# A change to a kernel

A Trainium2 kernel in Tile. Each change is traced through the code before it is run; then its result is given, and at the end why.

## The inputs

From the reference program:

~~~python
D_MODEL = 1024
BATCH = 1
SEQ = 1024
DEPTH = 2
DEC_BATCH = 8
DEC_SEQ = 8
PAST_LEN = 512
PAGE_SIZE = 128
N_META = 16
N_A_LAYERS = DEPTH // 2
N_B_LAYERS = DEPTH - N_A_LAYERS
H_A = 8
DK_A = D_MODEL // (2 * H_A)
DV_A = D_MODEL // H_A
CHUNK_A = 64
GATE_CAP = 15.0
H_B = 16
DH_B = D_MODEL // H_B
Q_BLOCK = 128
D_FF = -(-8 * D_MODEL // (3 * 256)) * 256
EPS = 1e-6
kernel_name = 'fox_mlstm_yoco_step'
_drawn_inputs = setup_inputs
def setup_inputs(seed: int = 0) -> dict:
    key = jax.random.key(seed)
    ks = jax.random.split(key, 32)
    f32 = jnp.float32
    n_pages = PAST_LEN // PAGE_SIZE
    n_phys = (DEC_BATCH * n_pages * 5) // 4
    HK, HV, HD = H_A * DK_A, H_A * DV_A, H_B * DH_B
    def nrm(k, shape, scale=1.0):
        return jax.random.normal(k, shape, f32) * scale
    def gain(k, shape):
        return 1.0 + 0.05 * jax.random.normal(k, shape, f32)
    page_table = jax.random.permutation(ks[8], n_phys)[:DEC_BATCH * n_pages].reshape(DEC_BATCH, n_pages).astype(jnp.int32)
    return {
        'x_prompt': nrm(ks[0], (BATCH, SEQ, D_MODEL)),
        'x_sample': nrm(ks[1], (DEC_BATCH, DEC_SEQ, D_MODEL)),
        'state_C': nrm(ks[2], (N_A_LAYERS, DEC_BATCH, H_A, DK_A, DV_A), 0.5),
        'state_n': nrm(ks[3], (N_A_LAYERS, DEC_BATCH, H_A, DK_A), 0.5),
        'state_m': nrm(ks[4], (N_A_LAYERS, DEC_BATCH, H_A)),
        'cache_k': nrm(ks[5], (n_phys, PAGE_SIZE, H_B, DH_B)),
        'cache_v': nrm(ks[6], (n_phys, PAGE_SIZE, H_B, DH_B)),
        'cache_logf': jax.nn.log_sigmoid(3.0 + nrm(ks[7], (n_phys, PAGE_SIZE, H_B))),
        'page_table': page_table,
        'meta_tokens': nrm(ks[9], (N_META, D_MODEL)),
        'norm_a': gain(ks[10], (N_A_LAYERS, D_MODEL)),
        'w_in_a': nrm(ks[11], (N_A_LAYERS, D_MODEL, 2 * HK + 2 * HV + 2 * H_A), D_MODEL ** -0.5),
        'b_ig_a': nrm(ks[12], (N_A_LAYERS, H_A), 0.5),
        'b_fg_a': 3.0 + nrm(ks[13], (N_A_LAYERS, H_A), 0.5),
        'mh_norm_a': gain(ks[14], (N_A_LAYERS, H_A, DV_A)),
        'w_out_a': nrm(ks[15], (N_A_LAYERS, HV, D_MODEL), HV ** -0.5),
        'norm_kv': gain(ks[16], (D_MODEL,)),
        'w_kvf': nrm(ks[17], (D_MODEL, 2 * HD + H_B), D_MODEL ** -0.5),
        'b_fg_b': 3.0 + nrm(ks[18], (H_B,), 0.5),
        'k_norm_b': gain(ks[19], (DH_B,)),
        'norm_b': gain(ks[20], (N_B_LAYERS, D_MODEL)),
        'w_qo_b': nrm(ks[21], (N_B_LAYERS, D_MODEL, HD + D_MODEL), D_MODEL ** -0.5),
        'q_norm_b': gain(ks[22], (N_B_LAYERS, DH_B)),
        'w_out_b': nrm(ks[23], (N_B_LAYERS, HD, D_MODEL), HD ** -0.5),
        'norm_ffn': gain(ks[24], (DEPTH, D_MODEL)),
        'w_gate_up': nrm(ks[25], (DEPTH, D_MODEL, 2 * D_FF), D_MODEL ** -0.5),
        'w_down': nrm(ks[26], (DEPTH, D_FF, D_MODEL), D_FF ** -0.5),
        'norm_final': gain(ks[27], (D_MODEL,)),
    }
def setup_inputs(seed=0):
    import zlib
    import numpy as np
    out = dict(_drawn_inputs(seed))
    spreads = {}
    factors = {'cache_logf': 2.945, 'norm_b': 8.0, 'q_norm_b': 8.0}
    for name, (base, spread) in spreads.items():
        noise = np.random.default_rng([zlib.crc32(name.encode()), seed]).standard_normal(out[name].shape)
        drawn = base * np.exp(spread * noise) if base else spread * noise
        out[name] = __import__('jax').numpy.asarray(drawn.astype(out[name].dtype))
    for name, factor in factors.items():
        out[name] = (out[name] * factor).astype(out[name].dtype)
    return out
~~~

## The kernel

This version passes the check below. Parts that the changes do not touch are left out, as marked.

~~~python
from contextlib import ExitStack
import concourse.bass as bass
import concourse.tile as tile
from concourse import mybir
from concourse.masks import make_identity
F32 = mybir.dt.float32
F32R = mybir.dt.float32r
I32 = mybir.dt.int32
AF = mybir.ActivationFunctionType
ALU = mybir.AluOpType
AX = mybir.AxisListType
PSUM = bass.MemoryType.PSUM
DRAM = bass.MemoryType.DRAM
P = 128
D = 1024
KT = D // P
NB, NQ = 8, 8
NS = NB * NQ
NM = 16
SEQ = 1024
T0 = NS + NM
T = T0 + SEQ
NP = NM + SEQ
TT = [(0, T0)] + [(T0 + P * i, T0 + P * (i + 1)) for i in range(SEQ // P)]
NT = len(TT)
GRP = [(0, 1, 2), (3, 4, 5), (6, 7, 8)]
TS = [(TT[g[0]][0], TT[g[-1]][1]) for g in GRP]
SL = max(b - a for a, b in TS)
HA, DK, DV = 8, 64, 128
HB, DH = 16, 64
DFF = 2816
NF = DFF // P
PAGE, NPG = 128, 4
PAST = PAGE * NPG
EPS = 1e-6
CAP = 15.0
# ... lines 37 to 42 stand in the diff
        self.n = 0
    def pool(self, name, bufs=1, **kw):
        if kw.get("space") is not DRAM:
            kw.setdefault("reuse_waits", "tile")
        return self.tc.tile_pool(name=name, bufs=bufs, **kw)
    def uid(self, s):
        self.n += 1
        return f"{s}_{self.n}"
    def mm3(self, ps, sh, sl, mh, ml, first, last):
        mm = self.nc.tensor.matmul
        mm(ps, sh, mh, start=first, stop=False)
        mm(ps, sh, ml, start=False, stop=False)
        mm(ps, sl, mh, start=False, stop=last)
    def consts(self):
        nc, I = self.nc, self.I
        c = self.ctx.enter_context(self.pool("const"))
        self.dram = self.ctx.enter_context(self.tc.tile_pool(name="scr", bufs=1, space=DRAM))
# ... lines 60 to 62 left out
        self.ones = c.tile([P, P], F32, name="ones")
        nc.vector.memset(self.ones, 1.0)
        self.eps = c.tile([P, 1], F32, name="eps")
        nc.vector.memset(self.eps, EPS)
        self.gain = c.tile([P, NG], F32, name="gain")
# ... lines 68 to 84 left out
    def load_w(self, pieces, g=None, nk=KT, keep=None):
        nc = self.nc
        n = sum(p.shape[1] for p in pieces)
        new = lambda pool, nm, dt, bufs: pool.tile([P, max(nk * n, self.wmin)], dt, name=self.uid(nm), tag=nm, bufs=bufs)[
            :, : nk * n].rearrange("p (k n) -> p k n", k=nk)
        if self.slots:
            x = self.slot
            cut = lambda t: t[:, : nk * n].rearrange("p (k n) -> p k n", k=nk)
            raw = cut(self.slots[x % 2])
            self.slot += 1
        else:
            raw = new(self.wp, "wraw", F32, self.wbufs[0])
        if self.slots and not keep:
            hi, lo = (cut(self.slots[y]) for y in (2 + x % 4, 6 + x % 4))
        else:
            pool, bufs = (keep, 1) if keep else (self.wp, self.wbufs[1])
            hi, lo = (new(pool, nm, F32R, bufs) for nm in ("whi", "wlo"))
        o = 0
        for p in pieces:
            w = p.shape[1]
            nc.sync.dma_start(raw[:, :, o : o + w], p.rearrange("(k p) n -> p k n", p=P))
            o += w
        if g is None:
            self.split(raw, hi, lo)
        else:
            for k in range(nk):
                gk = self.gain[:, g + k : g + k + 1]
                nc.scalar.activation(hi[:, k], raw[:, k], AF.Copy, scale=gk)
                nc.vector.scalar_tensor_tensor(out=lo[:, k], in0=raw[:, k], scalar=gk, in1=hi[:, k].bitcast(F32),
                                               op0=ALU.mult, op1=ALU.subtract)
        return hi, lo
    def split(self, src, hi, lo):
        self.nc.scalar.copy(hi, src)
        self.nc.vector.tensor_tensor(out=lo, in0=src, in1=hi.bitcast(F32), op=ALU.subtract)
# ... lines 119 to 134 left out
    def new_x(self, t):
        n = TS[t][1] - TS[t][0]
        self.X[t] = tuple(
            self.xp.tile([P, KT, n], F32R, name=self.uid(f"x{t}{s}"), tag=f"x{t}{s}") for s in "hl"
        )
        return self.X[t]
    def x_tile(self, i, k):
# ... lines 142 to 144 left out
        xh, xl = self.X[t]
        return xh[:, k, a:b], xl[:, k, a:b]
    def fm_cols(self, ps, wh, wl, t):
        xh, xl = self.X[t]
        for k in range(KT):
            self.mm3(ps, wh[:, k, :], wl[:, k, :], xh[:, k, :], xl[:, k, :], k == 0, k == KT - 1)
    def tm_proj(self, pieces, g, pp, tag, bufs, evac, then=None):
# ... lines 152 to 156 left out
        for i, (t0, t1) in enumerate(TT):
            m = t1 - t0
            ps = pp.tile([P, 512], F32, name=self.uid("tmps"), tag=tag, bufs=bufs)
            for k in range(KT):
                wh, wl = halves[k // 4]
                xh, xl = self.x_tile(i, k)
                self.mm3(ps[:m, :n], xh, xl, wh[:, k % 4, :], wl[:, k % 4, :], k == 0, k == KT - 1)
# ... lines 164 to 166 left out
    def add_sq(self, H, t, m, sp, x):
        nc = self.nc
        t0, t1 = TS[t]
        n = t1 - t0
        if x == 0:
            self.sums[t] = sp.tile([P, SL], F32, name=self.uid("ns"), tag="ns", bufs=2)
            nc.scalar.activation(self.sums[t][:, :n], H[t][:, m], AF.Square)
            return
        sq = sp.tile([P, SL], F32, name=self.uid("nq"), tag="nq", bufs=2)[:, :n]
# ... lines 176 to 182 stand in the diff
        ps = pp.tile([P, 512], F32, name=self.uid("nps"), tag="n")
        nc.tensor.matmul(ps[:, :n], self.ones, self.sums[t][:, :n], start=True, stop=True)
        r = sp.tile([P, SL], F32, name=self.uid("nr"), tag="nr")[:, :n]
        nc.scalar.activation(r, ps[:, :n], AF.Sqrt, scale=1.0 / D, bias=self.eps)
        for i in GRP[t]:
            yield
# ... lines 189 to 197 stand in the diff
                for k in range(2):
                    nc.vector.scalar_tensor_tensor(
                        out=y[:, k], in0=H[t][:, 2 * z + k], scalar=self.gain[:, g + 2 * z + k : g + 2 * z + k + 1],
                        in1=r, op0=ALU.mult, op1=ALU.mult)
            nc.scalar.copy(xh[:, ks, :], y)
            yield
            nc.vector.tensor_tensor(out=xl[:, ks, :], in0=y, in1=xh[:, ks, :].bitcast(F32), op=ALU.subtract)
    def run(self):
        nc, tc, I, O, ctx = self.nc, self.tc, self.I, self.O, self.ctx
        self.consts()
        self.hD = self.dram.tile([P, KT, T], F32, name="hD")
        self.X = {}
        self.wmin = 0
        self.slots = None
        cy, cb = ExitStack(), ExitStack()
        with ExitStack() as c1:
            self.xp = c1.enter_context(self.pool("x"))
            with ExitStack() as c2:
                vp = c2.enter_context(self.pool("vH"))
                vt = [vp.tile([P, 3 * HA * (DV + 1)], F32, name=f"vA{t}") for t in range(3)]
                heads = self.phase_a(vt)
                H = [v[:, : KT * (t1 - t0)].rearrange("p (k n) -> p k n", k=KT) for v, (t0, t1) in zip(vt, TS)]
                self.mlp(H, I["w_out_a"][0], 0, heads, cb)
            ys = cy.enter_context(self.pool("yS")).tile([P, KT, T0], F32, name="yS")
            self.phase_b(ys, cy.enter_context(self.pool("wg7")), cb)
            self.attend_prompt(ys)
            cy.close()
            hp = c1.enter_context(self.pool("H"))
            H = [hp.tile([P, KT, t1 - t0], F32, name=f"Ht{t}") for t, (t0, t1) in enumerate(TS)]
            self.mlp(H, I["w_out_b"][0], 1)
# ... lines 228 to 235 stand in the diff
            wp = cw.enter_context(self.pool(self.uid("slots"), side="right"))
            self.slot = 0
# ... lines 238 to 243 stand in the diff
                load = lambda e, t: e.dma_start(H[t], self.hD[:, :, TS[t][0] : TS[t][1]])
                ws = []
                for m in range(KT):
                    cut = lambda a: a[:, : KT * P].rearrange("p (k n) -> p k n", k=KT)
                    if cb:
                        raw = wp.tile([P, KT, P], F32, name=self.uid("woraw"), tag="raw", bufs=1) if m < 4 else cut(slots[m % 2])
                    else:
                        raw = cut(slots[1 - m % 2])
                    nc.sync.dma_start(raw, w[:, m * P : (m + 1) * P].rearrange("(k p) n -> p k n", p=P))
                    if (m < 4) == bool(cb):
                        both = wp.tile([P, 2, KT, P], F32R, name=self.uid("wo2"), tag="both", bufs=4)
                        ws.append((both[:, 0], both[:, 1]))
                    else:
                        ws.append((cut(slots[2 + m % 4]), cut(slots[6 + m % 4])))
                    self.split(raw, *ws[m])
                    t = m // 3
                    if m in (1, 4, 7) and (t == 0 or not heads):
                        load(nc.gpsimd if heads else nc.sync, t)
                def unit(t, m, x):
                    n = TS[t][1] - TS[t][0]
                    ps = pp.tile([P, 512], F32, name=self.uid("pops"), tag="po")
# ... lines 265 to 271 stand in the diff
                    for x in range(3):
                        unit(0, x, x)
                        for _ in range(2):
                            gate(1)
                    while gate(1):
                        pass
                    load(nc.gpsimd, 1)
                    H2 = [2]
                    for t, m in ((0, 3), (1, 0), (1, 1), (0, 4), (1, 2), (0, 5), (1, 3), (0, 6), (1, 4), (0, 7), (1, 5),
                                 (1, 6), (1, 7)):
                        unit(t, m, m)
                        if not gate(2) and H2:
                            load(nc.gpsimd, H2.pop())
                    run = (x for t in range(2) for x in norm(t))
                else:
                    for m in range(KT):
                        unit(0, m, m)
                    run = norm(0)
                    for m in range(KT):
                        unit(1, m, m)
                        next(run, None)
# ... lines 293 to 318 stand in the diff
        return f
    return deco
@_add(Net)
def load_x(self):
    nc, I = self.nc, self.I
    with self.pool("lx", bufs=2) as lp, self.pool("lxp", bufs=2, space=PSUM) as pp:
        gr = lp.tile([P, D], F32, name="gr", bufs=1)
        nc.scalar.dma_start(gr, I["norm_a"][0].partition_broadcast(P))
        for i, (t0, t1) in enumerate(TT):
            n = t1 - t0
            if i % 3 == 0:
                self.new_x(i // 3)
            xin = lp.tile([P, D], F32, name="xin", bufs=3)
# ... lines 332 to 336 left out
            xn = lp.tile([P, D], F32, name="xn")
# ... lines 338 to 344 left out
            for g in range(2):
                ks = slice(4 * g, 4 * g + 4)
# ... lines 347 to 351 left out
                xh, xl = self.X[i // 3]
# ... lines 353 to 361 left out
    nc, I, O = self.nc, self.I, self.O
# ... lines 363 to 373 left out
        self.fin = (tm, den, ssq)
# ... lines 375 to 392 left out
        pp = c3.enter_context(self.pool("ppA", bufs=2, space=PSUM))
# ... lines 394 to 432 left out
        def heads(gp, pp, tag="gh", op=None):
# ... lines 434 to 454 left out
    nc, I = self.nc, self.I
# ... lines 456 to 468 left out
        on = sp.tile([P, PAST], F32, name="cso")
        ps = pp.tile([P, 512], F32, name="csps")
        for n in range(NPG):
            nc.tensor.transpose(ps[:, n * P : n * P + P], lp[:, n].rearrange("p b h -> p (b h)"), self.ident)
        nc.scalar.activation(lt, ps, AF.Copy, scale=-1.0)
# ... lines 474 to 480 left out
    nc, I, O = self.nc, self.I, self.O
    tm, den, ssq = self.fin
    if True:
        bias = kp.tile([P, 16], F32, name="gbias")
# ... lines 485 to 593 left out
    nc, I, O = self.nc, self.I, self.O
# ... lines 595 to 597 left out
        for _ in range(n):
            next(fill, None)
    C = [kp.tile([P, 4, DV + 1], F32, name=f"C{a}") for a in range(3)]
    E = mybir.EngineType
# ... lines 602 to 606 left out
        load = lambda i: self.chunk_load(i, sets[i % 3], *args)
# ... lines 608 to 663 left out
    ps = pp.tile([P, P], F32, name="nnp", tag="cps")
# ... lines 665 to 671 left out
def chunk_load(self, i, rp, pp, kp, C, v, qkD, eD, wD, tm, eb=None):
    nc = self.nc
    t0, t1 = TT[i]
# ... lines 675 to 685 left out
    return dict(qk=qk, eb=eb, qw=qw, kw=kw)
@_add(Net)
def first_load(self, R, sp):
    nc, I = self.nc, self.I
# ... lines 690 to 703 left out
    ps = pp.tile([P, 512], F32, name="n0p", tag="sps")
# ... lines 705 to 753 left out
        ps = pp.tile([P, 2, DV + 1], F32, name=f"cp{i}{z}", tag="cps")
# ... lines 755 to 766 left out
def chunk_out(self, i, R, rp, pp, kp, C, v, qkD, eD, wD, tm, den, ssq, f, sp=None, exp=None):
# ... lines 768 to 770 left out
    at, qw = R["eb"], R["qw"]
    W = 96
    nps = []
    def done(ps, g, hs):
        hx = slice(hs[0], hs[0] + 3, 2)
        nc.vector.tensor_copy(den[:L, i, hx], ps[:L, :, DV])
        if i == 0:
            y = R["y"][g]
            nc.scalar.copy(y[:L], ps[:L, :, :DV])
            nps.append((y, hx))
        else:
            nc.scalar.copy(v(i)[:L, hx, :DV], ps[:L, :, :DV])
    new = lambda g: pp.tile([P, 2, DV + 1], F32, name=f"nps{i}{g}", tag="nps")
# ... lines 784 to 856 left out
    ps = pp.tile([P, P], F32, name="nnp", tag="cps")
# ... lines 858 to 864 left out
def norm_heads(self, t, v, rp):
# ... lines 866 to 875 left out
    nc.scalar.activation(f, f, AF.Sqrt, scale=1.0 / DV, bias=self.eps)
    yield
    nc.vector.reciprocal(f, f)
    nc.vector.tensor_tensor(out=f, in0=f, in1=rd, op=ALU.mult)
    for x, i in enumerate(GRP[t]):
        L = TT[i][1] - TT[i][0]
        nc.vector.tensor_tensor(
            out=v(i)[:L, :, :DV], in0=v(i)[:L, :, :DV], in1=f[:L, x, :].unsqueeze(2).broadcast_to([L, HA, DV]),
            op=ALU.mult)
        yield
@_add(Net)
def gate_head(self, t, h, v, og, gp, pp, tag):
    nc = self.nc
    yh, yl = self.X[t] if h else self.new_x(t)
    g0, g1 = TS[t]
    n = g1 - g0
    ps = pp.tile([P, 512], F32, name=self.uid("ghps"), tag=tag)
    for i in GRP[t]:
        t0, t1 = TT[i]
        nc.tensor.transpose(ps[:, t0 - g0 : t1 - g0], v(i)[: t1 - t0, h, :DV], self.ident[: t1 - t0, : t1 - t0])
    y = gp.tile([P, SL], F32, name=self.uid("yg"), tag="yg", bufs=3)
    nc.vector.scalar_tensor_tensor(out=y[:, :n], in0=ps[:, :n], scalar=self.gain[:, G_MH + h : G_MH + h + 1],
# ... lines 898 to 974 stand in the diff
    self.nc.scalar.dma_start(g, self.I["norm_final"].partition_broadcast(P))
    return g
@_add(Net)
def final(self, H, t, gr, sp, pools):
    nc, O = self.nc, self.O
    pp, pn = pools
    s0 = TS[t][0]
    ss = pn.tile([P, 512], F32, name=self.uid("fss"), tag="n")
    r = sp.tile([P, 3], F32, name=self.uid("fr"), tag="fr", bufs=2)
# ... lines 984 to 994 stand in the diff
            if (x, g) == (0, 1):
                for y, _, a, b in tiles:
                    nc.tensor.matmul(ss[: b - a, y : y + 1], self.sums[t][:, a - s0 : b - s0], self.ones[:, 0:1],
                                     start=True, stop=True)
                    nc.scalar.activation(r[: b - a, y : y + 1], ss[: b - a, y : y + 1], AF.Sqrt, scale=1.0 / D,
                                         bias=self.eps[: b - a])
                nc.vector.reciprocal(r, r)
            if x == 0 and g == 0:
                continue
            for xx, gg in (((0, 0), (0, 1)) if x == 0 else ((x, g),)):
# ... lines 1005 to 1017 stand in the diff
    self.value_scratch()
# ... lines 1019 to 1028 stand in the diff
                self.mm3(ps[:m, :256], xh, xl, wh[:, k % 4, :], wl[:, k % 4, :], k == 0, k == KT - 1)
            nc.scalar.copy(vs[:m, x], ps[:m, :256])
            for _ in norm:
                pass
        self.value_rows(vs, 3 * t, slice(0, 256))
@_add(Net)
def value_scratch(self):
    scr = lambda n, s: self.dram.tile(s, F32, name=n)
    self.vD = scr("vD", [NP, D])
    self.vsD = scr("vsD", [NS, D])
@_add(Net)
def value_rows(self, t, i0, cs):
    O = self.O
    n = t.shape[1]
    flat = lambda a: a.rearrange("t h d -> t (h d)")
    for po, so in ((flat(O["p_v"][0]), flat(O["s_v"].rearrange("b t h d -> (b t) h d"))), (self.vD, self.vsD)):
# ... lines 1045 to 1051 left out
def phase_b(self, ys, w7, cb):
    nc, I, O = self.nc, self.I, self.O
# ... lines 1054 to 1062 left out
    with self.pool("fb", bufs=2) as fp, self.pool("fbp", bufs=2, space=PSUM) as pp:
# ... lines 1064 to 1076 left out
        flat = lambda a: a.rearrange("t h d -> t (h d)")
# ... lines 1078 to 1096 left out
                raw = fp.tile([P, NT, 256], F32, name=self.uid("raw"), tag="raw")
                nc.gpsimd.memset(raw[NS:, 0, :], 0.0)
                ss = fp.tile([P, NT, 4], F32, name=self.uid("ss"), tag="ss")
# ... lines 1100 to 1146 left out
        w0 = gate(0)
        n = TS[0][1]
        ps = pp.tile([P, 512], F32, name="og0ps", tag="b", bufs=4)
# ... lines 1150 to 1174 left out
        with self.tc.manual_schedule(engines={mybir.EngineType.PE}):
# ... lines 1176 to 1179 left out
    self.slots = None
@_add(Net)
def forget(self, lf):
    nc, I, O = self.nc, self.I, self.O
# ... lines 1184 to 1200 left out
        on = fp.tile([HB, NP], F32, name="onB")
# ... lines 1202 to 1205 left out
        ps = pp.tile([P, 8, HB], F32, name="fgcq", tag="fg")
# ... lines 1207 to 1210 left out
def softmax_rows(self, pool, s, n, mx, cq, tag, bufs=3, divide=True):
# ... lines 1212 to 1223 left out
    nc, I, O = self.nc, self.I, self.O
# ... lines 1225 to 1228 left out
    on = sp.tile([P, NQ], F32, name="cson")
# ... lines 1230 to 1290 left out
    nc, I, O = self.nc, self.I, self.O
# ... lines 1292 to 1301 left out
        for _ in range(n):
            next(fill, None)
    def load(b):
        if b:
            self.load_page(sk, b)
        nck = s2.tile([P, PAST], F32, name=f"nck{b}", tag="nck")
        (nc.sync if b else nc.scalar).dma_start(nck, self.csE[b])
        vp = []
        for n in range(NPG):
            p = s2.tile([P, D], F32, name=f"vp{b}{n}", tag="vp", bufs=6)
            nc.sync.dma_start(p, I["cache_v"][bass.DynSlice(self.pages[b * NPG + n], 1)].rearrange(
                "a p h d -> (a p) (h d)"))
            vp.append(p)
        Q = qb[b % 2]
        for z in range(2):
            r = slice(z * 64, z * 64 + 64)
            for u in range(2):
                c = (2 * u + z) * NQ
                nc.vector.tensor_copy(Q[r, u::2, c : c + NQ], qt[r, u::2, b * NQ : (b + 1) * NQ])
        rows[b] = dict(kp=self.page.pop(b), vp=vp, nck=nck, Q=Q)
# ... lines 1322 to 1332 left out
            R["ps"] = pp.tile([P, PAST], F32, name=f"sps{b}", tag="s", bufs=1)
        for u in range(2):
            for c in range(4):
                nc.tensor.matmul(R["ps"][32 * c : 32 * c + 32, n * PAGE : (n + 1) * PAGE], R["Q"][:, 2 * c + u, :],
                                 R["kT", n][:, 2 * c + u, :], start=(u == 0), stop=(u == 1))
# ... lines 1338 to 1340 left out
        pn = R["pn"] = pp.tile([P, 512], F32, name=f"spn{b}", tag="sn", bufs=1)
# ... lines 1342 to 1346 left out
        nc.vector.tensor_tensor_reduce(out=s[:, :PAST], in0=R["ps"], in1=R["nck"], scale=1.0, scalar=NEG, op0=ALU.add,
                                       op1=ALU.max, accum_out=mx[:, 0:1])
# ... lines 1349 to 1353 left out
        s, pn = R["s"], R["pn"]
        pt = R["pt"] = s2.tile([P, 5, P], F32, name=f"ptS{b}", tag="ptS", bufs=1)
        ps = pp.tile([P, 4, P], F32, name=f"ptp{b}", tag="kt")
# ... lines 1357 to 1361 left out
    def product(b):
        R = rows[b]
        pt = R["pt"]
        po = R["po"] = pp.tile([P, 512], F32, name=f"po{b}", tag="po", bufs=1)
        for n in range(NPG + 1):
            for c in range(4):
                src, m = (R["vp"][n], P) if n < NPG else (vn, NS)
                nc.tensor.matmul(po[32 * c : 32 * c + 32, :256], pt[:m, n, 32 * c : 32 * c + 32],
                                 src[:, 256 * c : 256 * c + 256], start=(n == 0), stop=(n == NPG))
        od = s2.tile([P, 4, DH], F32, name=f"od{b}", tag="od", bufs=1)
        nc.vector.scalar_tensor_tensor(out=od, in0=po[:, :256].rearrange("p (x d) -> p x d", x=4), scalar=R["r"],
                                       in1=dm, op0=ALU.mult, op1=ALU.mult)
        o1 = R["o1"] = s2.tile([P, DH], F32, name=f"o1{b}", tag="o1", bufs=1)
        nc.vector.tensor_reduce(out=o1, in_=od.rearrange("p x d -> p d x"), op=ALU.add, axis=AX.X)
# ... lines 1376 to 1429 left out
        nm = sp.tile([P, NM], F32, name=f"nm{g}")
# ... lines 1431 to 1442 left out
        pn = pp.tile([P, 512], F32, name=f"mps{g}", tag="sn", bufs=1)
# ... lines 1444 to 1462 left out
    for _ in fill:
# ... lines 1464 to 1500 left out
        def place_k(hp, nm=None):
# ... lines 1502 to 1528 left out
        first, firstc, firsts = {}, {}, {}
# ... lines 1530 to 1532 left out
        first[1], firstc[1] = place_k(1), place_c(1)
# ... lines 1534 to 1541 left out
        first[0] = [place_k(0, "qh")]
# ... lines 1543 to 1577 left out
                    ps = [pp.tile([P, 512], F32, name=f"sp{hp}_{qb}_{c}_{z}", tag="sp", bufs=3) for z in range(2)]
# ... lines 1579 to 1693 left out
        E = mybir.EngineType
        with tc.manual_schedule(engines={E.PE, E.DVE, E.Activation, E.Pool}):
# ... lines 1696 to 1759 left out
    arrays, I, O = {}, {}, {}
# ... lines 1761 to 1763 left out
        I[name] = nc.dram_tensor(f"in_{name}", a.shape, _mybir.dt.from_np(a.dtype), kind="ExternalInput").ap()
# ... lines 1765 to 1770 left out
~~~

## The check

Each version is built for the chip and then run in the instruction-level simulator with its race detector on. The run must end, and the outputs must be finite and agree with the reference within bounds. A version can fail by a data race, a semaphore race, a deadlock, NaN or inf, wrong values, a read of memory that it has not written, or a refusal by the build. The simulator fills memory that was never written with NaN and refuses most reads of bytes that still belong to an earlier tile. Tile gives a tile its slot at its first write; tiles of one tag take their slots in the order in which the code first writes them, while other ready work may be reordered; a deadlock over slots is found when the kernel is built. The race detector takes semaphore waits and drains, with what follows from them, as order. Queue order serves between TensorE's matmuls and transposes, except in the row-tile case below; on another engine it does not order a compute instruction's write after an earlier compute instruction's read, whatever the distance. It also counts as data races, when nothing orders them, two engines on one PSUM bank and 32-partition quadrant, reads included; two matmuls from different row tiles of one tiling mode into one bank and quadrant; and two Pool instructions in which different Q7 cores both read or both write the same 16 partitions, the cores being counted from each operand's start partition. A wait on an engine's compute instruction covers its earlier compute instructions. Most reads of SBUF or PSUM bytes last written under another tensor's name are refused, padding included.

## Change 1, to the kernel above

~~~diff
--- before.py
+++ after.py
@@ -37,6 +37,82 @@
 NEG = -1.0e30
 G_A, G_F, G_KV, G_B, G_FIN, G_MH = 0, 8, 24, 32, 40, 48
 NG = 56
+class PairWeights:
+    def __init__(self, net, w, slots, H):
+        self.net, self.w = net, w
+        cut = lambda t, a=0: t[:, a : a + KT * P].rearrange("p (k n) -> p k n", k=KT)
+        flat = [h.rearrange("p k n -> p (k n)") for h in H]
+        self.raw = [(cut(slots[0]), cut(slots[1])), (cut(flat[0]), cut(flat[0], KT * P)),
+                    (cut(flat[2], 4 * SL), cut(flat[1], 2 * KT * P))]
+        self.both = [(cut(slots[2 + i]), cut(slots[6 + i])) for i in range(4)]
+    def load(self, x):
+        c0 = x % 2 * DFF + x // 2 * 2 * P
+        for i, r in enumerate(self.raw[x % 3]):
+            self.net.nc.sync.dma_start(r, self.w[:, c0 + i * P : c0 + i * P + P].rearrange("(k p) n -> p k n", p=P))
+    def split(self, x, i, to=None):
+        self.net.split(self.raw[x % 3][i], *(to or self.both[i]))
+    def sums(self, x, to=None):
+        r = self.raw[x % 3]
+        (a11, a12), (a21, a22) = ((y[:, :4], y[:, 4:]) for y in r)
+        (s2, s4), (s3, s1) = ((y[:, :4], y[:, 4:]) for y in to or r)
+        tt = self.net.nc.gpsimd.tensor_tensor
+        tt(out=s1, in0=a21, in1=a22, op=ALU.add)
+        tt(out=s3, in0=a11, in1=a21, op=ALU.subtract)
+        tt(out=s2, in0=s1, in1=a11, op=ALU.subtract)
+        tt(out=s4, in0=a12, in1=s2, op=ALU.subtract)
+    def split_sums(self, x, i, at=None):
+        self.net.split((at or self.raw[x % 3])[i], *self.both[2 + i])
+    def parts(self, x):
+        return self.both[:2], self.both[2:]
+class TwoNorms:
+    def __init__(self, net, H, g, sp, pp, Tx):
+        self.net, self.y1, self.y2, self.g, self.sp, self.pp, self.T = net, H[1], H[2], g, sp, pp, Tx
+        self.lo, self.hi = slice(0, 4), slice(4, 8)
+    def sub(self, o, a, b):
+        self.net.nc.vector.tensor_tensor(out=o, in0=a, in1=b, op=ALU.subtract)
+    def low(self, o, y, h):
+        self.sub(o, y, h.bitcast(F32))
+    def root(self):
+        net, nc = self.net, self.net.nc
+        ps = self.pp.tile([P, 512], F32, name=net.uid("nps"), tag="n")
+        nc.tensor.matmul(ps[:, :SL], net.ones, net.sums[2], start=True, stop=True)
+        self.r = self.sp.tile([P, SL], F32, name=net.uid("nr"), tag="nr")
+        nc.scalar.activation(self.r, ps[:, :SL], AF.Sqrt, scale=1.0 / D, bias=net.eps)
+    def inverse(self):
+        for x in range(3):
+            self.net.nc.vector.reciprocal(self.r[:, x * P : x * P + P], self.r[:, x * P : x * P + P])
+    def scaled(self):
+        net = self.net
+        self.x = net.new_x(2)
+        for k in range(KT):
+            net.nc.vector.scalar_tensor_tensor(out=self.y2[:, k], in0=self.y2[:, k],
+                                               scalar=net.gain[:, self.g + k : self.g + k + 1], in1=self.r,
+                                               op0=ALU.mult, op1=ALU.mult)
+    def first(self):
+        self.sub(self.y1[:, self.lo], self.y2[:, self.lo], self.y1[:, self.lo])
+        self.net.nc.scalar.copy(self.T[1][0], self.y1[:, self.lo])
+    def second(self):
+        net, nc, lo, hi, y1, y2 = self.net, self.net.nc, self.lo, self.hi, self.y1, self.y2
+        self.t2 = [net.ny(net.uid("t2")) for z in range(2)]
+        self.sub(y2[:, lo], y2[:, hi], y2[:, lo])
+        nc.scalar.copy(self.x[0][:, lo], y2[:, lo])
+        for z, t in enumerate(self.t2):
+            self.sub(t, y2[:, 4 + 2 * z : 6 + 2 * z], y1[:, 2 * z : 2 * z + 2])
+            nc.scalar.copy(self.T[2][0][:, 2 * z : 2 * z + 2], t)
+        self.low(self.x[1][:, lo], y2[:, lo], self.x[0][:, lo])
+        for z, t in enumerate(self.t2):
+            self.low(self.T[2][1][:, 2 * z : 2 * z + 2], t, self.T[2][0][:, 2 * z : 2 * z + 2])
+        nc.scalar.copy(self.x[0][:, hi], y2[:, hi])
+    def third(self):
+        for z, t in enumerate(self.t2):
+            ks = slice(4 + 2 * z, 6 + 2 * z)
+            self.sub(self.y1[:, ks], self.y1[:, ks], t)
+        self.net.nc.scalar.copy(self.T[4][0], self.y1[:, self.hi])
+        self.low(self.T[1][1], self.y1[:, self.lo], self.T[1][0])
+    def fourth(self):
+        self.low(self.T[4][1], self.y1[:, self.hi], self.T[4][0])
+    def fifth(self):
+        self.low(self.x[1][:, self.hi], self.y2[:, self.hi], self.x[0][:, self.hi])
 class Net:
     def __init__(self, ctx, tc, I, O):
         self.ctx, self.tc, self.nc, self.I, self.O = ctx, tc, tc.nc, I, O
@@ -176,7 +252,7 @@
         nc.scalar.activation(sq, H[t][:, m], AF.Square)
         s = self.sums[t][:, :n]
         (nc.vector if x == KT - 1 else nc.gpsimd).tensor_tensor(out=s, in0=s, in1=sq, op=ALU.add)
-    def norm_x(self, H, t, g, sp, pp):
+    def norm_x(self, H, t, g, sp, pp, inplace=False, psum=False):
         nc = self.nc
         t0, t1 = TS[t]
         n = t1 - t0
@@ -189,9 +265,15 @@
             rs = r[:, TT[i][0] - t0 : TT[i][1] - t0]
             nc.vector.reciprocal(rs, rs)
         xh, xl = self.new_x(t)
-        for z in range(4):
+        for k in range(KT if psum else 0):
+            y = pp.tile([P, 512], F32, name=self.uid("npy"), tag="n")[:, :n]
+            nc.vector.tensor_tensor(out=y, in0=H[t][:, k], in1=r, op=ALU.mult)
+            nc.scalar.copy(xh[:, k], y)
+            yield
+            nc.vector.tensor_tensor(out=xl[:, k], in0=y, in1=xh[:, k].bitcast(F32), op=ALU.subtract)
+        for z in range(0 if psum else 4):
             ks = slice(2 * z, 2 * z + 2)
-            y = sp.tile([P, 2, SL], F32, name=self.uid("ny"), tag="ny", bufs=3)[:, :, :n]
+            y = H[t][:, ks] if inplace else self.ny(self.uid("ny"))[:, :, :n]
             if g is None:
                 nc.vector.tensor_tensor(out=y, in0=H[t][:, ks], in1=r.unsqueeze(1).broadcast_to([P, 2, n]), op=ALU.mult)
             else:
@@ -228,8 +310,9 @@
     def mlp(self, H, w, l, heads=None, cb=None):
         nc = self.nc
         self.sums = {}
-        with self.pool(self.uid("nsp")) as sp, self.pool(self.uid("npp"), bufs=2, space=PSUM) as pn, \
-                self.tc.manual_schedule(engines={mybir.EngineType.PE}):
+        with self.pool(self.uid("nsp")) as sp, self.pool(self.uid("npp"), bufs=2, space=PSUM) as pn:
+            self.ny = lambda nm: sp.tile([P, 2, SL], F32, name=nm, tag="ny", bufs=3)
+            self.nq = lambda nm: sp.tile([P, SL], F32, name=nm, tag="nq", bufs=2)
             if cb:
                 self.wmin = 4 * 272
             cw = cb or ExitStack()
@@ -238,6 +321,7 @@
             slots = {x: wp.tile([P, max(self.wmin, KT * P)], F32 if x < 2 else F32R, name=self.uid("slot"))
                      for x in (range(10) if cb else (*range(2, 10), 0, 1))}
             with ExitStack() as c:
+                c.enter_context(self.tc.manual_schedule(engines={mybir.EngineType.PE}))
                 gp = c.enter_context(self.pool(self.uid("gh")))
                 wp = c.enter_context(self.pool(self.uid("wo")))
                 pp = c.enter_context(self.pool(self.uid("po"), bufs=3, space=PSUM))
@@ -265,7 +349,11 @@
                     self.fm_cols(ps[:, :n], *ws[m], t)
                     nc.vector.tensor_tensor(out=H[t][:, m], in0=H[t][:, m], in1=ps[:, :n], op=ALU.add)
                     self.add_sq(H, t, m, sp, x)
-                norm = lambda t: self.norm_x(H, t, G_F + 8 * l, sp, pn)
+                    if t == 2:
+                        nc.gpsimd.dma_start(self.hD[:, m, TS[t][0] : TS[t][1]], H[t][:, m])
+                    elif x == KT - 1:
+                        nc.gpsimd.dma_start(self.hD[:, :, TS[t][0] : TS[t][1]], H[t])
+                norm = lambda t: self.norm_x(H, t, G_F + 8 * l, sp, pn, inplace=t == 1)
                 if heads:
                     gate = heads(gp, c.enter_context(self.pool("ghp", bufs=2, space=PSUM)), "gh",
                                  lambda n: sp.tile([P, 2, SL], F32, name=n, tag="ny", bufs=3)[:, 0])
@@ -293,26 +381,37 @@
                     for _ in run:
                         pass
                     run = norm(1)
-                first = []
+                weights = PairWeights(self, self.I["w_gate_up"][l], slots, H)
                 for x, m in enumerate((4, 5, 6, 7, 0, 1, 2, 3) if cb else range(KT)):
                     unit(2, m, x)
                     for _ in range(2):
                         next(run, None)
-                    if x in (3, 5):
-                        self.slots = slots
-                        first.append(self.load_w([self.I["w_gate_up"][l][:, (x == 5) * DFF : (x == 5) * DFF + P]]))
+                    if x == 3:
+                        weights.load(0)
+                    elif x == 4:
+                        weights.load(1)
+                    elif x == 5:
+                        weights.split(0, 0)
+                        weights.split(0, 1)
+                        weights.sums(0)
+                    elif x == 6:
+                        weights.split_sums(0, 0)
+                        weights.split_sums(0, 1)
                 for _ in run:
                     pass
+                weights.sums(1, weights.raw[0])
+                self.slots = slots
             with cw if not cb else ExitStack():
                 each = lambda t, m: self.add_sq(H, t, m, sp, m)
+                norm2 = lambda Tx: TwoNorms(self, H, G_F + 8 * l, sp, pn, Tx)
                 if cb:
                     def after(t):
                         nc.gpsimd.dma_start(self.hD[:, :, TS[t][0] : TS[t][1]], H[t])
-                        return self.norm_x(H, t, None, sp, pn)
-                    self.ffn(H, l, first, norm(2), each, after, self.first_values)
+                        return self.norm_x(H, t, None, sp, pn, psum=t < 2)
+                    self.ffn(H, l, weights, norm2, each, after, self.first_values)
                 else:
                     fin = self.final_setup(sp)
-                    self.ffn(H, l, first, norm(2), each, None, lambda fp, pp, last: self.final(H, last, fin, sp, (pp, pn)))
+                    self.ffn(H, l, weights, norm2, each, None, lambda fp, pp, last: self.final(H, last, fin, sp, (pp, pn)))
 def _add(cls):
     def deco(f):
         setattr(cls, f.__name__, f)
@@ -898,77 +997,253 @@
                                    in1=og[:, :n], op0=ALU.mult, op1=ALU.mult)
     self.split(y[:, :n], yh[:, h, :], yl[:, h, :])
 @_add(Net)
-def ffn(self, H, l, first, begin, each, after, end):
+def ffn(self, H, l, weights, norm, each, after, end):
     nc, I = self.nc, self.I
-    wg, wd = I["w_gate_up"][l], I["w_down"][l]
-    CH = 2
-    with self.pool(f"ffn{l}", bufs=2) as fp, self.pool(f"ffnp{l}", bufs=3, space=PSUM) as pp:
-        acts = {}
-        def gate_up(f):
-            ah = fp.tile([P, T], F32R, name=f"ah{l}_{f}", tag="ah", bufs=4)
-            al = fp.tile([P, T], F32R, name=f"al{l}_{f}", tag="al", bufs=4)
-            ss = {}
-            w = dict(enumerate(first)) if f == 0 else {}
-            order = [(u, t) for u in range(2) for t in range(3)]
-            if f == 0:
-                order = [(0, 0), (0, 1), (1, 0), (1, 1), (0, 2), (1, 2)]
-            for x, (u, t) in enumerate(order):
-                for _ in range(3 if f == 0 and x in (1, 2) else 99 if f == 0 and x == 3 else 0):
-                    next(begin, None)
-                if u not in w:
-                    c0 = u * DFF + f * P
-                    w[u] = self.load_w([wg[:, c0 : c0 + P]])
-                t0, t1 = TS[t]
-                n = t1 - t0
-                ps = pp.tile([P, 512], F32, name=self.uid("fps"), tag="f")
-                self.fm_cols(ps[:, :n], *w[u], t)
-                if u == 0:
-                    s = fp.tile([P, SL], F32, name=self.uid("fs"), tag="fs", bufs=4)
-                    nc.scalar.activation(s[:, :n], ps[:, :n], AF.Silu)
-                    ss[t] = s
+    E = mybir.EngineType
+    fixed = lambda *e: self.tc.manual_schedule(engines={E.PE, *e})
+    wd = I["w_down"][l]
+    size = [b - a for a, b in TS]
+    flat = [h.rearrange("p k n -> p (k n)") for h in H]
+    hT = [self.dram.tile([P, NF, n], F32, name=f"hT{l}_{t}") for t, n in enumerate(size)]
+    with self.pool(f"ffn{l}") as fp, self.pool(f"ffnp{l}", space=PSUM) as pp:
+        Tx = {x: tuple(fp.tile([P, 4, SL], F32R, name=f"T{l}_{x}{s}") for s in "hl") for x in (2, 1, 4)}
+        fs0 = fp.tile([P, 3 * SL], F32, name=f"fs{l}")
+        fs = [fs0[:, x * SL : x * SL + SL] for x in range(3)]
+        fs += [flat[0][:, 2048 : 2048 + SL]] + [flat[2][:, a : a + SL] for a in (0, SL, 2 * SL, 3 * SL, 2560)]
+        fs += [flat[1][:, a * SL : a * SL + SL] for a in range(5)]
+        turn = [0]
+        def place():
+            turn[0] += 1
+            return fs[(turn[0] - 1) % len(fs)]
+        bank = lambda nm, tag: pp.tile([P, 512], F32, name=self.uid(nm), tag=tag, bufs=2 if tag == "f" else 4)
+        tt = nc.vector.tensor_tensor
+        add = lambda o, i, j: tt(out=o, in0=i, in1=j, op=ALU.add)
+        half = lambda w, z: tuple(y[:, 4 * z : 4 * z + 4] for y in w)
+        keep = {}
+        class Unit:
+            def __init__(u, x, a=None):
+                u.odd, u.f = x % 2, x // 2 * 2
+                b, u.s = weights.parts(x)
+                u.a = a or b
+                u.ps, u.c = {}, None
+            def product(u, b, w, x, first, tag="d"):
+                if first:
+                    u.ps[b] = bank(f"m{b}", "d")[:, :SL]
+                for k in range(4):
+                    for i, (p, q) in enumerate(((0, 0), (0, 1), (1, 0))):
+                        nc.tensor.matmul(u.ps[b], w[p][:, k], x[q][:, k], start=first and k == i == 0,
+                                         stop=k == 3 and i == 2, skip_group_check=True)
+            def done(u, t, i, o, src):
+                n = size[t]
+                if u.odd:
+                    tt(out=o[:, :n], in0=src[:, :n], in1=keep[t, i][:, :n], op=ALU.mult)
+                    nc.sync.dma_start(hT[t][:, u.f + i], o[:, :n])
                 else:
-                    s = ss[t]
-                    nc.vector.tensor_tensor(out=s[:, :n], in0=ps[:, :n], in1=s[:, :n], op=ALU.mult)
-                    self.split(s[:, :n], ah[:, t0:t1], al[:, t0:t1])
-            acts[f] = (ah, al)
-        def down(c0, c1):
-            last = c1 - c0 > 1
-            hv = [[self.load_w([wd[c * CH * P : (c + 1) * CH * P, z * 512 : z * 512 + 512]], nk=CH)
-                   for c in range(c0, c1)] for z in range(2)]
-            nk = CH * (c1 - c0)
-            steps = iter(())
-            for z0 in ((None,) if last else (0, 1)):
-                for t, (t0, t1) in enumerate(TS):
-                    for m in (range(8) if last else range(4 * z0, 4 * z0 + 4)):
-                        ms = slice((m % 4) * P, (m % 4) * P + P)
-                        ps = pp.tile([P, 512], F32, name=self.uid("dps"), tag="d")
-                        o = ps[:, : t1 - t0]
-                        for k in range(nk):
-                            wh, wl = hv[m // 4][k // CH]
-                            ah, al = acts[c0 * CH + k]
-                            self.mm3(o, wh[:, k % CH, ms], wl[:, k % CH, ms], ah[:, t0:t1], al[:, t0:t1], k == 0,
-                                     k == nk - 1)
-                        nc.vector.tensor_tensor(out=H[t][:, m], in0=H[t][:, m], in1=o, op=ALU.add)
-                        if last:
-                            each(t, m)
-                            next(steps, None)
-                            if after is None and t and m == 1:
-                                end(fp, pp, t - 1)
-                    if last and after is None:
-                        if t == 2:
-                            end(fp, pp, t)
-                    elif last:
-                        for _ in steps:
-                            pass
-                        steps = after(t)
-            if last and after:
-                end(fp, pp, steps)
-        NC = NF // CH
-        for f in range(NF):
-            gate_up(f)
-            if f >= CH and f % CH == 0 and f // CH < NC - 1:
-                down(f // CH - 1, f // CH)
-        down(NC - 2, NC)
+                    nc.scalar.activation(o[:, :n], src[:, :n], AF.Silu)
+                    keep[t, i] = o
+            def own(u, t, i):
+                return keep[t, i] if u.odd else place()
+            def w(u, i, ks=range(KT)):
+                if 0 in ks:
+                    u.ps["w", i] = bank("fps", "f")
+                ps = u.ps["w", i][:, : size[0]]
+                xh, xl = self.X[0]
+                for k in ks:
+                    self.mm3(ps, u.a[i][0][:, k], u.a[i][1][:, k], xh[:, k], xl[:, k], k == 0, k == KT - 1)
+            def w_out(u, i):
+                u.done(0, i, u.own(0, i), u.ps["w", i])
+            def m1(u):
+                u.product(1, half(u.a[0], 0), half(self.X[1], 0), True)
+            def m1_out(u, o=None):
+                u.c = place() if o is None else o
+                nc.scalar.copy(u.c, u.ps[1])
+            def m2(u):
+                u.product(1, half(u.a[0], 1), half(self.X[1], 1), False)
+            def m2_out(u):
+                u.done(1, 0, u.own(1, 0), u.ps[1])
+            def m6(u):
+                u.product(2, half(u.s[0], 0), Tx[2], True)
+            def m6_out(u):
+                add(u.c, u.c, u.ps[2])
+            def m7(u):
+                u.product(3, half(u.s[1], 0), half(self.X[2], 0), True)
+            def m7_out(u):
+                u.v = place()
+                add(u.v, u.c, u.ps[3])
+            def m5(u):
+                u.product(4, half(u.s[1], 1), Tx[1], True)
+            def m5_out(u):
+                add(u.v, u.v, u.ps[4])
+                u.done(2, 1, u.v, u.v)
+            def m4(u):
+                u.product(3, half(u.a[1], 1), Tx[4], False)
+            def m4_out(u):
+                o = place()
+                add(o, u.c, u.ps[3])
+                u.done(1, 1, o, o)
+            def m3(u):
+                u.product(4, half(u.s[0], 1), half(self.X[2], 1), False)
+            def m3_out(u):
+                add(u.c, u.c, u.ps[4])
+                u.done(2, 0, u.c, u.c)
+            def do(u, *names):
+                for n in names:
+                    i = [int(n[1])] if n[0] == "w" else []
+                    n = "w" if i else n
+                    getattr(u, n)(*i)
+                    getattr(u, n + "_out")(*i)
+        cut = lambda ts, n: [tuple(y.rearrange("p k n -> p (k n)")[:, i * 2 * SL : i * 2 * SL + 2 * SL] for y in ts)
+                             for i in range(n)]
+        NC = NF // 2
+        seq = [(t, z, c) for t in range(3) for z in range(2)
+               for c in ((*range(1, NC), 0) if (t, z) == (2, 1) else range(NC))]
+        hseq = [i for i, (t, z, c) in enumerate(seq) if z == 0 or (t, c) == (2, 0)]
+        hraw, hpart, wraw, wpart = {}, {}, {}, {}
+        def h_load(j):
+            if j < len(hseq):
+                t, z, c = seq[hseq[j]]
+                n = size[t]
+                hraw[j] = self.ny(f"hr{l}_{j}").rearrange("p k n -> p (k n)")[:, : 2 * n].rearrange("p (k n) -> p k n", k=2)
+                nc.gpsimd.dma_start(hraw[j], hT[t][:, 2 * c : 2 * c + 2])
+        def h_split(j):
+            if j < len(hseq):
+                t, z, c = seq[hseq[j]]
+                x0, x1, x2 = (cut(self.X[y], n) for y, n in ((0, 3), (1, 4), (2, 4)))
+                a = [y for x in (2, 1, 4) for y in cut(Tx[x], 2)] + x2
+                y = a[2] if z else [x0 + x1 + a[:4], a[4:] + x1 + a[:1], a[1:] + a[:1] + a[1:2]][t][c]
+                hpart[t, c] = tuple(p[:, : 2 * size[t]].rearrange("p (k n) -> p k n", k=2) for p in y)
+                self.split(hraw.pop(j), *hpart[t, c])
+        view = lambda y: y[:, : KT * P].rearrange("p (k n) -> p k n", k=2)
+        def w_load(i):
+            if i < len(seq):
+                t, z, c = seq[i]
+                wraw[i] = view((self.slots[0], self.slots[1], fs0)[i % 3])
+                nc.sync.dma_start(wraw[i], wd[2 * c * P : 2 * c * P + 2 * P, 512 * z : 512 * z + 512].rearrange(
+                    "(k p) n -> p k n", p=P))
+        def w_split(i):
+            if i < len(seq):
+                wpart[i] = tuple(view(self.slots[y + i % 4]) for y in (2, 6))
+                self.split(wraw.pop(i), *wpart[i])
+        with fixed(E.DVE, E.Activation):
+            n = norm(Tx)
+            a1 = tuple(y.rearrange("p k n -> p (k n)")[:, : KT * P].rearrange("p (k n) -> p k n", k=KT) for y in Tx[4])
+            weights.split(1, 0, a1)
+            g, u = Unit(0), Unit(1, [a1, weights.parts(1)[0][1]])
+            g.w(0, range(5))
+            n.root()
+            g.w(0, range(5, KT))
+            g.w_out(0)
+            g.do("m1")
+            n.inverse()
+            g.do("w1")
+            n.scaled()
+            g.do("m2")
+            n.first()
+            u.m1()
+            u.m1_out(self.nq(f"c{l}"))
+            n.second()
+            u.w(0)
+            u.m2()
+            n.third()
+            g.m7()
+            g.m6()
+            n.fourth()
+            g.m6_out()
+            g.m7_out()
+            g.do("m5")
+            n.fifth()
+            weights.load(2)
+            g.do("m4")
+            weights.split(1, 1)
+            weights.split_sums(1, 1, weights.raw[0])
+            g.do("m3")
+            u.w_out(0)
+            u.m2_out()
+            weights.split_sums(1, 0, weights.raw[0])
+            u.do("w1", "m6")
+            weights.split(2, 0)
+            u.do("m7", "m5", "m4")
+            weights.split(2, 1)
+            weights.sums(2)
+            weights.load(3)
+            u.do("m3")
+            weights.split_sums(2, 0)
+            weights.split_sums(2, 1)
+        with fixed():
+            for x in range(2, NF - 1):
+                if x + 2 < NF:
+                    weights.load(x + 2)
+                u = Unit(x)
+                u.do("w0", "w1", "m1", "m6", "m2")
+                weights.split(x + 1, 0)
+                u.do("m7", "m5", "m4")
+                weights.split(x + 1, 1)
+                weights.sums(x + 1)
+                if x == NF - 2:
+                    for j in range(3):
+                        h_load(j)
+                u.do("m3")
+                weights.split_sums(x + 1, 0)
+                weights.split_sums(x + 1, 1)
+        with fixed(E.DVE, E.Activation):
+            u = Unit(NF - 1)
+            w_load(0)
+            w_load(1)
+            u.do("w0", "w1", "m1")
+            h_split(0)
+            h_split(1)
+            u.do("m6", "m2")
+            w_split(0)
+            h_load(3)
+            h_load(4)
+            u.do("m7", "m5", "m4")
+            w_split(1)
+            u.do("m3")
+            for i in range(2, 5):
+                w_load(i)
+            steps, acc, pend, hj = iter(()), {}, [], 2
+            def ends(t):
+                nonlocal steps
+                steps = after(t) if after else end(fp, pp, t)
+            for i, (t, z, c) in enumerate(seq):
+                n = size[t]
+                lead, last = i % NC == 0, i % NC == NC - 1
+                wh, wl = wpart.pop(i)
+                ah, al = hpart[t, c]
+                for m in range(4):
+                    if lead:
+                        acc[m] = bank("dps", "d")
+                    o = acc[m][:, :n]
+                    ms = slice(m * P, m * P + P)
+                    for k in range(2):
+                        self.mm3(o, wh[:, k, ms], wl[:, k, ms], ah[:, k], al[:, k], lead and k == 0, last and k == 1)
+                    if last:
+                        add(H[t][:, 4 * z + m], H[t][:, 4 * z + m], o)
+                        pend.append(lambda t=t, m=4 * z + m: each(t, m))
+                        if i == len(seq) - 1:
+                            while pend:
+                                pend.pop(0)()
+                if last and z and t < 2:
+                    pend.append(lambda t=t: ends(t))
+                w_split(i + 2)
+                if i + 2 in hseq:
+                    h_split(hj)
+                    h_load(hj + 3)
+                    hj += 1
+                w_load(i + 5)
+                if i in (2, 16, 38):
+                    y = (2, 16, 38).index(i)
+                    nc.gpsimd.dma_start(H[y], self.hD[:, :, TS[y][0] : TS[y][1]])
+                next(steps, None)
+                if not last:
+                    for _ in range(2):
+                        if pend:
+                            pend.pop(0)()
+            if after:
+                end(fp, pp, after(2))
+            else:
+                for _ in end(fp, pp, 2):
+                    pass
 @_add(Net)
 def final_setup(self, sp):
     g = sp.tile([P, D], F32, name="gfin")
@@ -984,11 +1259,13 @@
     nc.vector.memset(r, 1.0)
     tiles = [(x, i, TT[i][0], TT[i][1]) for x, i in enumerate(GRP[t])]
     turned = []
+    out = H[(2, 0, 1)[t]].rearrange("p k n -> p (k n)")
+    out = [out[:, x % 5 * 512 : x % 5 * 512 + 512] for x in range(6)]
     for x, i, t0, t1 in tiles:
         L = t1 - t0
         for g in range(2):
-            ps = (pn.tile([P, 512], F32, name=self.uid("fin"), tag="n") if (x, g) == (1, 1) else
-                  pp.tile([P, 512], F32, name=self.uid("fin"), tag="f"))
+            d = t == 2 and x
+            ps = pp.tile([P, 512], F32, name=self.uid("fin"), tag="d" if d else "f", bufs=4 if d else 2)
             for k in range(4):
                 nc.tensor.transpose(ps[:L, k * P : k * P + P], H[t][:, 4 * g + k, t0 - s0 : t1 - s0], self.ident)
             turned.append(ps)
@@ -1005,13 +1282,14 @@
                 _, ii, a, b = tiles[xx]
                 L = b - a
                 gs = slice(gg * 512, gg * 512 + 512)
-                o = sp.tile([P, 2, SL], F32, name=self.uid("ny"), tag="ny", bufs=3).rearrange("p k t -> p (k t)")[:, :512]
+                o = out.pop(0)
                 nc.vector.scalar_tensor_tensor(out=o[:L], in0=turned[2 * xx + gg][:L], scalar=r[:L, xx : xx + 1],
                                                in1=gr[:L, gs], op0=ALU.mult, op1=ALU.mult)
                 if ii == 0:
                     nc.sync.dma_start(O["y_sample"].rearrange("b t d -> (b t) d")[:, gs], o[:NS])
                 else:
                     nc.sync.dma_start(O["y_prompt"][0, (ii - 1) * P : ii * P, gs], o)
+        yield
 @_add(Net)
 def first_values(self, fp, pp, norm):
     nc = self.nc
@@ -1019,10 +1297,10 @@
     w = self.I["w_kvf"]
     halves = [self.load_w([w[z * 512 : (z + 1) * 512, D : D + 256]], G_KV + 4 * z, nk=4) for z in range(2)]
     for t in range(3):
-        vs = fp.tile([P, T], F32, name=f"vf{t}", tag="ah", bufs=4)[:, :768].rearrange("p (i d) -> p i d", i=3)
+        vs = self.ny(f"vf{t}").rearrange("p k t -> p (k t)").rearrange("p (i d) -> p i d", i=3)
         for x, i in enumerate(GRP[t]):
             m = TT[i][1] - TT[i][0]
-            ps = pp.tile([P, 512], F32, name=self.uid("tmps"), tag="f")
+            ps = pp.tile([P, 512], F32, name=self.uid("tmps"), tag="f", bufs=2)
             for k in range(KT):
                 wh, wl = halves[k // 4]
                 xh, xl = self.x_tile(i, k)
~~~

### Trace

1. Hunks in order.
 - `PairWeights`: raw pairs in slots 0/1, in H[0] and in H[2]/H[1]; split pairs in slots 2..9.
 - `TwoNorms`: H[1], H[2], X[2] and Tx[1], Tx[2], Tx[4].
 - `norm_x`: gains `inplace` and a PSUM path (tag n).
 - `mlp`: PE order moves into `c`; hD is saved after the units; new weight preload.
 - `ffn`: seven-product pairs, hT in DRAM, new down projection, banks f×2 and d×4.
 - `final`: becomes a generator, staging in another H, d banks for t=2.
 - `first_values`: vs moves from tag ah to tag ny.

2. Space. Lengths are 336, 384, 384. The old ffn pool: 8 × 1104 × 4 = 35328 B plus fs 4 × 1536 = 6144, so 41472 B. The new one: six [4,384] tiles of 6144 B = 36864, plus fs0 4608, so 41472 B. These are equal. PSUM is f 2 + d 4 + n 2 = 8 banks.

3. H as scratch. Flat lengths are 2688, 3072, 3072. raw[1] is flat[0] 0:2048. raw[2] is flat[2] 1536:2560 and flat[1] 2048:3072. Places are flat[0] 2048:2432, flat[2] 0:1536 and 2560:2944, and flat[1] 0:1920. No two of these overlap.

4. Is H saved before being overwritten? `weights.load(1)` at x == 4 writes H[0]. The save is issued by unit(0,7,7). With heads, norm(0) has 3 + 4 yields, so eight nexts by x=3 end it. Without heads it ends earlier. norm(1) works in place on H[1] only after unit(1,7,7) has saved it. H[2] is saved per m before `scaled` rewrites it. These are tile accesses whose waits Tile makes from this code order.

5. Are slots 2..9 still weights at x == 5? With cb, m=4..7 live there and are used at x=0..3; without cb, m=0..3 at x=0..3. `split(0, 0)` starts at x=5, so both are past. `sums(0)` is traced after both splits. In place: s1 onto a22, s3 onto a21, s2 onto a11, s4 onto a12; each overwritten operand is dead by then. The Pool operands are all in SBUF from partition 0, so each core keeps its own partitions.

6. Algebra. S1=a21+a22, S2=S1−a11, S3=a11−a21, S4=a12−S2. T1=x2lo−x1lo, T3=x2hi−x2lo, T2=x2hi−T1, and y1 hi = x1hi−T2 = −T4. m1+m2 gives block 0 of t=1. c=M1+M6. v=c+M7, then +M5 gives block 1 of t=2. ps[3]=M7+S·(−T4 product), and adding c gives block 1 of t=1. ps[4]=M5+M3, and adding c gives block 0 of t=2. All four agree with the standard seven-product form, sign included.

7. Accumulation after a read. m1 starts bank ps[1], ACT copies it, m2 continues with start False. Each tile has its own bank, so no other start clears its bits; the Trainium skill's PSUM page says a matmul without the first flag adds where the bit is set and allows a synchronised read in mid-group. The copy and m2 touch one tile, so a wait lies between them. `skip_group_check=True` skips the group check for these matmuls.

8. First pair by hand. a1 lies in Tx[4] and serves u.m1, u.w(0), u.m2; only then does `third` write T[4][0]. Places for g: fs0, fs1, fs2, flat[0] 2048, flat[2] 0, flat[2] 384. The last two overwrite T3, whose final read is in `second`. u takes flat[2] 768 and 1152. `load(2)` follows `fifth`, the last read of y2 hi; y1 hi was last read in `fourth`. Unit 2 then takes flat[2] 2560 and flat[1] 0..1920, past `third`. d banks: g.ps1, u.ps1, g.ps3, g.ps2, then g.ps4 takes the bank freed by g.m2_out. u.m6 follows u.m2_out. No circle.

9. Middle trips. Fourteen places against nine per pair: a kept value lives at most nine turns. `split(x+1, 0)` follows w0, m1, m2; `split(x+1, 1)` follows w1 and m4; `split_sums` follows m3. load(x+2) goes into raw[(x+2)%3], whose previous pair x−1 was split a trip earlier. At x=20 nothing is loaded. x=21 lies in raw[0], split before w_load(0).

10. Down projection. seq has 66 entries, hseq 34. Splits 0, 1 go first, then hj=2 at i=0; loads keep j+3, three ny slots. a has 10 pieces; the lists have 3+4+4, 6+4+1, 9+1+1 = 11 entries. Does t=2's c=10 overwrite c=0 in a[1]? It does, and c=0 is split again into a[2] for entry 65, after c=1's last use at entry 55. X[0] is replaced in after(0), about i=28, past t=0's end at 21. t=1 ends at 43, before after(1) at 46. t=2 splits into Tx and X[2] only. w raw turns by 3 and parts by 4: w_load(i+5) refills the raw just split.

11. H reloads at i=2, 16, 38 precede the adds at 10, 32, 54. final(0) stages in H[2] at about i=24..28, before the reload at 38; final(1) in H[0], final(2) in H[1], both finished. Pieces reach 5 × 512 = 2560 ≤ 2688. Six pops match six outputs. ends(0) starts at i=24, and 11 yields finish before i=46; after(1) has 19 nexts left.

12. `norm_x` PSUM path: DVE writes fp32, with one PSUM input in the subtract. ACT and DVE reads of y's bank belong to one tile and are serialised.

13. Tag ny in `first_values`: vf0 is first written, then norm's four ny tiles run while vf0 lives, with three slots and DVE and ACT in fixed order. With strict rotation the third ny would wait for vf0, whose copies stand later on ACT. Slots come from a free pool, though, and each ny ends with its xl subtract before the next, so a free slot exists. The old hr tiles are all split by then.

14. Operands: Tx, X and slots 2..9 are F32R and written by ACT or DVE as such. ns has two slots; the old sums[2] is last read by `root`, before the new sums[0]. Names `steps`, `n`, `i` resolve in their scopes.

15. Forecast: no fault found. The riskiest new access is vf in tag ny beside norm's tiles, closed by slots being taken from a free pool and by the per-z order in `norm_x`. Next is T[4] holding weight a1, closed by `n.third()` standing after `u.m2()`. The version should pass.

Verdict before the run: it passes the check (chance of passing: 77 in 100).

### Result

The version passed the check.

## Why change 1 passed

A near version deadlocked:

~~~text
DeadlockException: Deadlock detected!
Tile ny_593_10361 (needed by I-10362, InstTensorTensor from kernel.py::273) is waiting for a slot of tag 'ny' of pool 'nsp_303' (bufs=3); all of that tag's slots are held by hr0_20_10291, hr0_21_10323, hr0_22_10355.
If the tiles on a line above must be live at the same time, raise bufs= for their tag or give some of them another tag.
  line 2038, in kernel: with tile.TileContext(nc) as tc:
~~~

From that version to this one (the hunks that bear on the fault; one other is left out):

~~~diff
--- before.py
+++ after.py
@@ -254,5 +253,5 @@
         s = self.sums[t][:, :n]
         (nc.vector if x == KT - 1 else nc.gpsimd).tensor_tensor(out=s, in0=s, in1=sq, op=ALU.add)
-    def norm_x(self, H, t, g, sp, pp, inplace=False):
+    def norm_x(self, H, t, g, sp, pp, inplace=False, psum=False):
         nc = self.nc
         t0, t1 = TS[t]
@@ -267,5 +266,11 @@
             nc.vector.reciprocal(rs, rs)
         xh, xl = self.new_x(t)
-        for z in range(4):
+        for k in range(KT if psum else 0):
+            y = pp.tile([P, 512], F32, name=self.uid("npy"), tag="n")[:, :n]
+            nc.vector.tensor_tensor(out=y, in0=H[t][:, k], in1=r, op=ALU.mult)
+            nc.scalar.copy(xh[:, k], y)
+            yield
+            nc.vector.tensor_tensor(out=xl[:, k], in0=y, in1=xh[:, k].bitcast(F32), op=ALU.subtract)
+        for z in range(0 if psum else 4):
             ks = slice(2 * z, 2 * z + 2)
             y = H[t][:, ks] if inplace else self.ny(self.uid("ny"))[:, :, :n]
@@ -403,5 +408,5 @@
                     def after(t):
                         nc.gpsimd.dma_start(self.hD[:, :, TS[t][0] : TS[t][1]], H[t])
-                        return self.norm_x(H, t, None, sp, pn)
+                        return self.norm_x(H, t, None, sp, pn, psum=t < 2)
                     self.ffn(H, l, weights, norm2, each, after, self.first_values)
                 else:
@@ -1255,4 +1260,6 @@
     tiles = [(x, i, TT[i][0], TT[i][1]) for x, i in enumerate(GRP[t])]
     turned = []
+    out = H[(2, 0, 1)[t]].rearrange("p k n -> p (k n)")
+    out = [out[:, x % 5 * 512 : x % 5 * 512 + 512] for x in range(6)]
     for x, i, t0, t1 in tiles:
         L = t1 - t0
@@ -1276,5 +1283,5 @@
                 L = b - a
                 gs = slice(gg * 512, gg * 512 + 512)
-                o = self.ny(self.uid("ny")).rearrange("p k t -> p (k t)")[:, :512]
+                o = out.pop(0)
                 nc.vector.scalar_tensor_tensor(out=o[:L], in0=turned[2 * xx + gg][:L], scalar=r[:L, xx : xx + 1],
                                                in1=gr[:L, gs], op0=ALU.mult, op1=ALU.mult)
~~~

The place most likely to break was the `ny` tag, three slots, during the down projection. `h_load` keeps three `hr` tiles there: each trip with `i + 2 in hseq` runs `h_split(hj)` and then `h_load(hj + 3)`.

In the near version `after(0)` also took its `y` from `self.ny`. Its generator is set at i=24 and first stepped at i=25; the fourth step, at i=28, reaches the first multiply. Trip 28 has just split piece 19 and loaded piece 22, so `hr0_20`, `hr0_21` and `hr0_22` hold every slot, exactly as the message says. Piece 20 is split only at i=29, behind the stuck multiply in the order fixed by `with fixed(E.DVE, E.Activation):`. The build therefore finds a circle.

Here `psum=t < 2` sends that `y` to PSUM tag `n`. `after(2)` still uses `ny`, but the last piece, 33, was split at i=63. `final` draws from `out.pop(0)`, staged in another `H`; with `ny` it would meet the same three held slots in layer 1 (not run).

The deciding rule, from the message and the code: a fixed-order instruction cannot wait for a slot whose release stands later in that order.

On a chip. No chip run of this version is shown, and a pass in the simulator leaves that open.

The trace in hindsight. The forecast was right, but the main risk was not closed. Step 10 counts "three ny slots" and step 12 checks the PSUM path only for operands and banks; neither sets norm's `y` against the three live `hr` tiles. Step 13 asks the right slot question only for `vf0`, after those tiles are gone.

Step 9 is false: "whose previous pair x−1 was split a trip earlier". Trip x splits pair x+1, so pair x−1 was split in trip x−2, two trips earlier, or before the loop for x=2 and 3. The conclusion stands. Step 6 misnames one weight: in "S·(−T4 product)" the factor is a22, since `m4` takes `half(u.a[1], 1)` and no sum; the algebra with a22 still agrees.

Other counts hold: 41472 B, 8 banks, 14 places, 66 and 34 entries, 19 nexts. The pass bears out step 13's claim that the slots suffice.

To carry over. When a change keeps prefetched tiles in every slot of a tag, list each other user of that tag that runs meanwhile under a fixed engine order, and check that a release comes before its first write.
